# A change to a kernel

A Trainium2 kernel in raw Bass. Each change is traced through the code before it is run; then its result is given, and at the end why.

## The inputs

From the reference program:

~~~python
D_MODEL = 1024
BATCH = 1
SEQ = 512
DEPTH = 1
DEC_BATCH = 8
DEC_SEQ = 8
PAST_LEN = 2048
PAGE_SIZE = 128
M_HEADS = 4
M_HEAD_DIM = 128
M_WIDTH = M_HEADS * M_HEAD_DIM
M_CHUNK = 64
CONV_WIDTH = 4
QK_WIDTH = 2 * M_WIDTH
A_HEADS = 4
A_HEAD_DIM = 128
A_GROUP_WIDTH = A_HEADS * A_HEAD_DIM
WINDOWS = (128, 512, 2048)
DILATIONS = (1, 4, 16)
N_GROUPS = 3
A_OUT_WIDTH = A_GROUP_WIDTH
IN_SPLITS = (QK_WIDTH, M_WIDTH, M_WIDTH, M_HEADS, M_HEADS) + (A_GROUP_WIDTH,) * (3 * N_GROUPS) + (D_MODEL, D_MODEL)
D_IN = sum(IN_SPLITS)
P_HEADS = 8
P_QDIM = 256
P_HALF = P_QDIM // 2
P_NKEYS = 128
P_EXPERTS = P_NKEYS * P_NKEYS
P_TOPK = 16
P_TOKEN_BLOCK = 256
RMS_EPS = 1e-6
kernel_name = 'hybrid_mlstm_dilated_attn_peer_step'
~~~

The reference program's inputs, by name, type and shape:

~~~text
x_prompt: float32 [1, 512, 1024]
x_sample: float32 [8, 8, 1024]
cache_win0_kv: float32 [1, 8, 128, 2, 4, 128]
cache_win1_kv: float32 [1, 8, 512, 2, 4, 128]
cache_win2_kv: float32 [1, 8, 2048, 2, 4, 128]
state_mlstm_C: float32 [1, 8, 4, 128, 128]
state_mlstm_n: float32 [1, 8, 4, 128]
state_mlstm_m: float32 [1, 8, 4]
state_conv: float32 [1, 8, 3, 1024]
c_prompt: float32 [1, 1024]
c_sample: float32 [8, 1024]
w_ada: float32 [1, 1024, 6144]
b_ada: float32 [1, 6144]
g_pre1: float32 [1, 1024]
g_post1: float32 [1, 1024]
g_pre2: float32 [1, 1024]
g_post2: float32 [1, 1024]
w_in: float32 [1, 1024, 8712]
conv_w: float32 [1, 4, 1024]
conv_b: float32 [1, 1024]
b_igate: float32 [1, 4]
b_fgate: float32 [1, 4]
mh_norm_g: float32 [1, 512]
w_a: float32 [1, 512, 1024]
w_b: float32 [1, 512, 1024]
w_out: float32 [1, 1024, 1024]
peer_wq: float32 [1, 1024, 2048]
peer_k1: float32 [1, 128, 128]
peer_k2: float32 [1, 128, 128]
peer_u: float32 [1, 16384, 1024]
peer_v: float32 [1, 16384, 1024]
~~~

## The kernel

This version passes the check below. Parts that the changes do not touch are left out, as marked.

~~~python
from contextlib import ExitStack
import numpy as np
import concourse.bass as bass
from concourse import mybir
F32 = mybir.dt.float32
U32 = mybir.dt.uint32
ALU = mybir.AluOpType
ACT = mybir.ActivationFunctionType
AX = mybir.AxisListType.X
P = 128
D = 1024
KD = D // P
SEQ = 512
PT = SEQ // P
NS, LS = 8, 8
TS = NS * LS
T = SEQ + TS
TH = T // 2
H = 4
G = 3
WINDOWS = (128, 512, 2048)
DILATIONS = (1, 4, 16)
RES = (1, 4, 8)
# ... lines 24 to 26 left out
NKEYS = 128
SLOTS = PH * TOPK
# ... lines 29 to 34 left out
STEP = P + 2
NR = 3
NCH = PT + 1
def tile_rows(i):
    return P if i < PT else TS
def heads_of(i):
    return PH if i < PT else PH // 2
def tile_cols(i):
    return slice(i * P, i * P + tile_rows(i))
# ... lines 44 to 110 left out
        self.eng, self.sem, self.n = eng, sem, 0
# ... lines 112 to 115 left out
def modulated_input(nc, k, d, n, held):
# ... lines 117 to 119 left out
    with ExitStack() as ctx:
        sb = lambda n, s, dt=F32: ctx.enter_context(nc.sbuf_tensor(n, s, dt))
# ... lines 122 to 131 left out
        s_c, s_pad, s_silu, s_mm, s_part, s_fold, s_mod, s_chain, s_ident, s_const, s_x, s_sq, s_ms, s_rt, s_xn, s_tr, s_ev, s_in, s_shift = (
            k.sem("ada_" + name) for name in ("c", "pad", "silu", "mm", "part", "fold", "mod", "chain", "ident", "const", "x",
                                              "sq", "ms", "rt", "xn", "turned", "taken", "input", "shift"))
        ps = k.ps
        SAMPLE, FOLD, TURN = 2, 3, 4
        with nc.Block() as block:
# ... lines 138 to 148 left out
            def _(act):
# ... lines 150 to 164 left out
                for c in range(KD):
                    act.wait_ge(s_tr, c + 1)
                    act.activation(k.hT[:, c, 0:SEQ], ps[:, TURN + c % 4, :], ACT.Copy).then_inc(s_ev, 1)
# ... lines 168 to 176 left out
            def _(pe):
                def chunk(at):
# ... lines 179 to 186 left out
                    mm.then_inc(s_mm, 1)
# ... lines 188 to 214 left out
            def _(dve):
                chain = Chain(dve, s_chain)
                def take(at):
                    dve.wait_ge(s_mm, at + 1)
# ... lines 219 to 264 left out
class LateModulation:
    CHUNKS = 4 * D // CHUNK
    FIRST = 2 * D // CHUNK
    SLOTS = 1
    BANK = 7
    def __init__(self, nc, k, d, ctx):
        sb = lambda n, s: ctx.enter_context(nc.sbuf_tensor(n, s, F32, side="right"))
# ... lines 272 to 275 left out
        self.ready = [k.sem(f"late_w_ready{r}") for r in range(self.SLOTS)]
        self.s_mm, self.s_in, self.s_taken, self.s_rows, self.s_out = (
            k.sem("late_" + n) for n in ("mm", "in", "taken", "rows", "out"))
    def load(self, sp, chunks):
        for w in chunks:
            if w >= self.SLOTS:
                sp.wait_ge(self.s_mm, w - self.SLOTS + 1)
# ... lines 283 to 287 left out
    def product(self, pe, w):
        pe.wait_ge(self.ready[w % self.SLOTS], 16 * (w // self.SLOTS + 1))
        if w >= 4:
            pe.wait_ge(self.s_taken, w // 4)
        for c in range(KD):
            for j in range(4):
                mm = pe.matmul(self.k.ps[32 * j:32 * j + 32, self.BANK, (w % 4) * P:(w % 4 + 1) * P], self.k.cs[:, c, :],
                               self.ring[:, w % self.SLOTS, c, j * P:(j + 1) * P], start=c == 0, stop=c == KD - 1)
        mm.then_inc(self.s_mm, 1)
    def take(self, dve, half):
# ... lines 298 to 300 left out
        dve.wait_ge(self.s_mm, 4 * half + 4)
# ... lines 302 to 316 left out
def weight_ring(nc, k, name, ctx, slots, side=None):
    ring = Shared()
    ring.w = ctx.enter_context(nc.sbuf_tensor(name + "_ring", [P, slots, KD, CHUNK], F32, side=side))
    ring.ready = [k.sem(f"{name}_w_ready{r}") for r in range(slots)]
    ring.slots, ring.loaded = slots, 0
    return ring
def project(nc, k, name, rhsT, jobs, early=None, late=None, masks=None, samples=None):
# ... lines 324 to 329 left out
    with ExitStack() as ctx:
        held = early or weight_ring(nc, k, name, ctx, NR)
        wring, ready, slots = held.w, held.ready, held.slots
        s_mm, s_ev, s_half, s_whole = (k.sem(f"{name}_{n}") for n in ("mm", "taken", "half", "whole"))
        folded = [u for u, (n, j) in enumerate(units) if jobs[n][0] == "token" and j == PT]
        ps = k.ps
        with nc.Block() as block:
            @block.gpsimd
            def _(pool):
                for u in range(len(units) - 3):
                    pool.wait_ge(s_mm, u + 1)
# ... lines 341 to 344 left out
            def _(sp):
# ... lines 346 to 350 left out
                for n in range(held.loaded, len(jobs)):
                    if n >= slots:
                        sp.wait_ge(s_mm, last_unit[n - slots] + 1)
# ... lines 354 to 360 left out
            def _(pe):
                for u, (n, j) in enumerate(units):
# ... lines 363 to 367 left out
                    if u in folded:
# ... lines 369 to 373 left out
                        mm.then_inc(s_mm, 1)
# ... lines 375 to 384 left out
                    mm.then_inc(s_mm, 1)
# ... lines 386 to 388 left out
            def _(dve):
                taken = 0
                for f, u in enumerate(folded):
# ... lines 392 to 394 left out
                    dve.wait_ge(s_mm, u + 1)
                    dve.tensor_copy(samples(f), ps[TS:P, u % 2, :]).then_inc(s_half, 1)
                    dve.wait_ge(s_half, f + 1)
                    dve.tensor_tensor(samples(f), samples(f), ps[0:TS, u % 2, :], ALU.add).then_inc(s_whole, 1)
            @block.scalar
            def _(act):
                for u, (n, j) in enumerate(units):
                    if u in folded:
                        act.wait_ge(s_whole, folded.index(u) + 1)
                        act.wait_ge(s_ev, u)
                        act.sem_inc(s_ev, 1)
                        continue
                    act.wait_ge(s_mm, u + 1)
# ... lines 408 to 426 left out
class Masks:
    def __init__(self, nc, k, d, ctx):
        self.d = d
        self.tile = ctx.enter_context(nc.sbuf_tensor("pa_masks", [P, G, SEQ], F32))
        self.loaded = k.sem("pa_masks")
# ... lines 432 to 435 left out
class MlstmProjections:
    SLOTS = 2
    BANK = 6
    WIDE = CHUNK // 2
    def __init__(self, nc, k, d, m, ctx):
        self.k, self.m = k, m
        self.ring = ctx.enter_context(nc.sbuf_tensor("mp_ring", [P, self.SLOTS, KD, self.WIDE], F32))
        self.ready = [k.sem(f"mp_w_ready{r}") for r in range(self.SLOTS)]
        self.s_mm, self.s_taken = k.sem("mp_mm"), k.sem("mp_taken")
        self.weights = d["w_mlstm"]
        self.loads = 6
        self.pieces, self.last = [], []
# ... lines 448 to 451 left out
    def load(self, sp, loads):
        for n in loads:
            if n >= self.SLOTS:
                sp.wait_ge(self.s_mm, self.last[n - self.SLOTS])
            sp.dma_start(self.ring[:, n % self.SLOTS], self.weights[n]).then_inc(self.ready[n % self.SLOTS], 16)
    def product(self, pe, count):
        for u in range(self.done_pe, self.done_pe + count):
            n, j = self.pieces[u]
            if j == 0:
                pe.wait_ge(self.ready[n % self.SLOTS], 16 * (n // self.SLOTS + 1))
            if u >= 2:
                pe.wait_ge(self.s_taken, u - 1)
            w, hT, bank = self.ring[:, n % self.SLOTS], self.k.hT, self.BANK + u % 2
            for c in range(KD):
                on = dict(start=c == 0, stop=c == KD - 1)
                if n < 4:
                    mm = pe.matmul(self.k.ps[:, bank, 0:TH], w[:, c, j // 2 * P:(j // 2 + 1) * P],
                                   hT[:, c, j % 2 * TH:(j % 2 + 1) * TH], **on)
                else:
                    mm = pe.matmul(self.k.ps[0:tile_rows(j), bank, 0:self.WIDE], hT[:, c, tile_cols(j)], w[:, c, :], **on)
            mm.then_inc(self.s_mm, 1)
        self.done_pe += count
    def take(self, act, count):
        m = self.m
        for u in range(self.done_act, self.done_act + count):
            n, j = self.pieces[u]
            res = self.k.ps[:, self.BANK + u % 2, :]
            act.wait_ge(self.s_mm, u + 1)
# ... lines 480 to 487 left out
            else:
                r, first = tile_rows(j), n % 2 * H // 2
# ... lines 490 to 493 left out
def prompt_attention(nc, k, d, a, m):
    steps = [(i, h) for i in range(PT) for h in range(H)]
    N = len(steps)
    with ExitStack() as ctx:
        sb = lambda n, s, dt=F32: ctx.enter_context(nc.sbuf_tensor(n, s, dt))
# ... lines 499 to 504 left out
        s_s, s_max, s_exp, s_norm, s_t, s_te, s_pv, s_o, s_chain, s_kv = (
            k.sem("pa_" + n) for n in ("scores", "max", "exp", "norm", "turned", "turned_taken", "pv",
                                       "out", "chain", "kv"))
        ps = k.ps
# ... lines 509 to 512 left out
        with nc.Block() as block:
# ... lines 514 to 530 left out
            def _(pe):
                def scores(s):
                    i, h = steps[s]
                    if s >= 1:
                        pe.wait_ge(s_max, s)
                    for g, first, n, _ in key_cols(i):
                        mm = pe.matmul(ps[:, g, 0:n], a.qk[:, 2 * g * H + h, i * P:(i + 1) * P],
                                       a.qk[:, (2 * g + 1) * H + h, first:first + n], start=True, stop=True)
                    mm.then_inc(s_s, 1)
# ... lines 540 to 581 left out
            def _(act):
                def turned(s):
# ... lines 584 to 595 left out
                    act.activation(k.oaT[:, h, i * P:(i + 1) * P], pv, ACT.Copy).then_inc(s_o, 1)
# ... lines 597 to 604 left out
class SampleAttention:
# ... lines 606 to 612 left out
    AQ = NS // QUADS
    QT = AQ * LS
    OLD, NEW = G * P, G * TS
    SCORES, NEWS = 5, 7
    TURNED, OUT, SUMS = 5, 7, 3
    def __init__(self, nc, k, d, ctx):
        self.k, self.d = k, d
        sb = lambda n, s: ctx.enter_context(nc.sbuf_tensor(n, s, F32))
        self.ring = sb("sa_ring", [P, self.SR, len(self.UNITS[0]) * H * P])
        self.spread = sb("sa_spread", [P, self.NZ, (self.NW + 1) * self.QT])
        self.sc = sb("sa_sc", [P, self.QUADS, self.OLD + self.NEW])
# ... lines 624 to 629 left out
        self.ready = [k.sem(f"sa_ready{r}") for r in range(self.SR)]
        self.arrived = [0] * self.SR
        (self.s_zero, self.s_mask, self.s_used, self.s_spread, self.s_news, self.s_nb, self.s_exp, self.s_norm, self.s_turned,
         self.s_taken, self.s_chain, self.s_out) = (
            k.sem("sa_" + n) for n in ("zero", "mask", "used", "spread", "news", "max", "exp", "norm", "turned", "taken",
                                       "chain", "out"))
        self.jobs = [(v, s, part) for v in range(2) for s in range(NS) for part in range(self.PARTS)]
    def load(self, sp, jobs):
        d, ring = self.d, self.ring
        for n in jobs:
# ... lines 640 to 646 left out
            else:
                for g in sorted({g for g, _ in units}):
                    mine = [(u, r) for u, (g_, r) in enumerate(units) if g_ == g]
                    at, first, many = mine[0][0], mine[0][1], len(mine)
# ... lines 651 to 700 left out
    def product(self, pe, n):
        ps, QT = self.k.ps, self.QT
        v, s = divmod(n, NS)
        q = s // self.AQ
        pe.wait_ge(self.s_spread, n + 1)
        w = 0
        for part, units in enumerate(self.UNITS):
            slot = (n * self.PARTS + part) % self.SR
            self.arrived[slot] += 32 if v and part == 0 else 16
            pe.wait_ge(self.ready[slot], self.arrived[slot])
            for u, (g, r) in enumerate(units):
                last = s % self.AQ == self.AQ - 1 and r == RES[g] - 1 and (v == 0 or g == G - 1)
                for h in range(H):
                    rows = slice(h * QT, (h + 1) * QT)
                    o = ps[rows, self.OUT, q * P:(q + 1) * P] if v else ps[rows, self.SCORES + q, g * P:(g + 1) * P]
                    at = (w + 1) * QT - (s % self.AQ + 1) * LS
                    mm = pe.matmul(o, self.spread[:, n % self.NZ, at:at + QT],
                                   self.ring[:, slot, (u * H + h) * P:(u * H + h + 1) * P],
                                   start=False, stop=last, skip_group_check=True)
                    w += 1
            mm.then_inc(self.s_used, 1)
    def masked(self, dve, chain):
        smask, ps, sc, OLD, NEW = self.smask, self.k.ps, self.sc, self.OLD, self.NEW
# ... lines 724 to 743 left out
    def turn(self, pe):
        OLD, sc, ident = self.OLD, self.sc, self.k.ident
# ... lines 746 to 751 left out
    def take_new(self, act):
        ps, pN = self.k.ps, self.pN
# ... lines 754 to 756 left out
        act.activation(self.pT[:].rearrange("p a n -> p (a n)"),
                       ps[:, self.TURNED:self.TURNED + 2, :].rearrange("p b n -> p (b n)")[:, 0:self.QUADS * G * P],
                       ACT.Copy).then_inc(self.s_taken, 1)
# ... lines 760 to 769 left out
    def take_sums(self, act):
        act.wait_ge(self.s_used, 2 * NS * self.PARTS)
        act.activation(self.sc[:, 0, 0:self.QUADS * P], self.k.ps[:, self.OUT, 0:self.QUADS * P],
                       ACT.Copy).then_inc(self.s_taken, 1)
# ... lines 774 to 796 left out
def conv_and_gates(nc, k, d, m, sa):
    RAWS = NS * (CW - 1 + LS)
    with ExitStack() as ctx:
        sb = lambda n, s, dt=F32: ctx.enter_context(nc.sbuf_tensor(n, s, dt))
# ... lines 801 to 814 left out
        s_wg, ow_ready, s_om, s_ot = k.sem("cg_wg_ready"), k.sem("cg_ow_ready"), k.sem("cg_o_mm"), k.sem("cg_o_taken")
        mprev = sb("cg_mprev", [H, PT + NS])
        mlast = sb("cg_mlast", [H, PT + NS])
        s_in, s_st, s_gm, s_gt, s_lf, s_f, s_cv, s_silu, s_rows, s_exp, s_tr, s_chain, s_out, s_new, s_mn, s_sc = (
            k.sem("cg_" + n) for n in ("in", "state", "gate_mm", "gate_taken", "logf", "f_abs", "conv", "silu", "rows",
                                       "exp", "turned", "chain", "out", "new", "mnew", "kscale"))
        s_one, s_zero = k.sem("cg_act"), k.sem("cg_rows_zero")
        ps = k.ps
# ... lines 823 to 826 left out
        with nc.Block() as block:
# ... lines 828 to 851 left out
            def _(pool):
# ... lines 853 to 858 left out
                ins.then_inc(s_sc, 1)
                pool.wait_ge(s_sc, 1)
# ... lines 861 to 900 left out
            def _(act):
# ... lines 902 to 910 left out
                def output_gates(us):
                    for u in us:
# ... lines 913 to 915 left out
                        act.activation(m.o[0:r, j, o:o + WIDE], ps[0:r, 1 + u % 3, 0:WIDE], ACT.Copy).then_inc(s_ot, 1)
# ... lines 917 to 945 left out
            def _(dve):
# ... lines 947 to 973 left out
                def gate_rows():
# ... lines 975 to 979 left out
                    first = lambda t: t[:, SEQ:T].rearrange("h (s l) -> h s l", s=NS)[:, :, 0]
# ... lines 981 to 1028 left out
class Merge:
# ... lines 1030 to 1033 left out
    def __init__(self, nc, k, d, o, ctx):
        self.k, self.d, self.o = k, d, o
        self.sig = ctx.enter_context(nc.sbuf_tensor("mg_sig", [P, 2, GROUPED], F32))
        self.s_gate, self.s_branch, self.s_sig, self.s_taken, self.s_add = (
            k.sem("mg_" + n) for n in ("gate", "branch", "sigmoid", "taken", "add"))
# ... lines 1039 to 1043 left out
    def product(self, pe, t):
        k, unit = self.k, self.o.unit[:, t % 2]
        pe.wait_ge(self.o.unit_ready[t % 2], 16 * (t // 2 + 1))
        if t >= 1:
            pe.wait_ge(self.s_sig, t)
        for c in range(KD):
            mm = pe.matmul(k.ps[:, self.GATE, self.COLS], unit[:, c, :], k.hT[:, c, 0:GROUPED], start=c == 0,
                           stop=c == KD - 1)
        mm.then_inc(self.s_gate, 1)
        if t >= 1:
            pe.wait_ge(self.s_taken, t)
        src = k.oaT if self.ORDER[t] % 2 else k.hmT
        for c in range(H):
            mm = pe.matmul(k.ps[:, self.BRANCH, self.COLS], unit[:, KD + c, :], src[:, c, 0:GROUPED], start=c == 0,
                           stop=c == H - 1)
        mm.then_inc(self.s_branch, 1)
# ... lines 1060 to 1066 left out
    def take(self, dve, t):
        b, sig, merged = t % KD, self.sig[:, t % 2, :], self.o.merged
# ... lines 1069 to 1072 left out
        if t >= KD:
            dve.wait_ge(self.s_taken, t + 1)
            dve.tensor_tensor(merged[:, b, :], merged[:, b, :], sig, ALU.add).then_inc(self.s_add, 1)
def mlstm_and_merge(nc, k, d, m, sa, o):
# ... lines 1077 to 1080 left out
    with ExitStack() as ctx:
        sb = lambda n, s, dt=F32: ctx.enter_context(nc.sbuf_tensor(n, s, dt))
# ... lines 1083 to 1098 left out
        s_in, s_pre, s_e, s_w, s_s, s_mid, s_iw, s_h1, s_ms, s_rt, s_hn, s_tr, s_tt, s_c, s_vm, s_su, s_sc, s_dec, s_z, s_qm, s_out, s_chain = (
            k.sem("ml_" + n) for n in ("in", "pre", "expo", "w", "s", "mid", "inter", "sum", "ms", "root", "h", "turned",
                                       "turned_taken", "state", "vmask", "seq_update", "seq_state", "decayed", "zero",
                                       "qmask", "out", "chain"))
        ps = k.ps
# ... lines 1104 to 1106 left out
        LAST_HEAD = {INTRA: (0, 0), INTER: (4, 0), NEXT: (0, STEP)}
        def summed(bank, h, r):
            bank, o = (bank, h * STEP) if h < H - 1 else LAST_HEAD[bank]
# ... lines 1110 to 1112 left out
        with nc.Block() as block:
            @block.sync
            def _(sp):
# ... lines 1116 to 1132 left out
                for q in range(4):
                    n, half = divmod(q, 2)
                    cs = slice(half * KD // 2, (half + 1) * KD // 2)
                    sp.dma_start(o.w[:, n, cs, :], d["w_out"][n][:, cs, :]).then_inc(o.s_w[n], 16)
# ... lines 1137 to 1143 left out
                sp.wait_ge(s_sc, 1 + H)
# ... lines 1145 to 1172 left out
            def _(pe):
                def scores(c):
                    r, cols = tile_rows(c), tile_cols(c)
                    if c >= 1:
                        pe.wait_ge(s_c, c)
                        pe.wait_ge(s_iw, c)
                        pe.wait_ge(s_h1, c)
                    for h in range(H):
                        o = h * P
                        pe.transpose(ps[0:r, 0, o:o + P], m.qk[:, H + h, cols], k.ident[:])
                        pe.matmul(ps[0:r, 1, o:o + r], k.sel[:, o:o + r], m.M[:, cols], start=True, stop=True)
                        mm = pe.matmul(ps[0:r, 2, o:o + r], m.qk[:, H + h, cols], m.qk[:, h, cols],
                                       start=True, stop=True)
                    mm.then_inc(s_pre, 1)
# ... lines 1187 to 1213 left out
                def update(h):
                    if h >= 2:
                        pe.wait_ge(s_sc, h)
# ... lines 1217 to 1228 left out
                for c in range(1, NCH):
                    scores(c)
                    turn(c - 1)
                    if c == LAST:
                        pe.wait_ge(s_tt, GROUP)
# ... lines 1234 to 1256 left out
            def _(act):
# ... lines 1258 to 1260 left out
                for c in range(NCH):
# ... lines 1262 to 1265 left out
                    ins.then_inc(s_w, 1)
# ... lines 1267 to 1282 left out
                    act.activation(rt[0:r], ms[0:r], ACT.Sqrt).then_inc(s_rt, 1)
# ... lines 1284 to 1292 left out
            def _(dve):
# ... lines 1294 to 1297 left out
                for c in range(NCH):
# ... lines 1299 to 1306 left out
                    dve.wait_ge(s_w, c + 1)
# ... lines 1308 to 1358 left out
                dve.tensor_tensor(n0, n0, ps[:, 0, 0:H * NS].rearrange("p (h s) -> p h s", h=H), ALU.add).then_inc(s_sc, 1)
                for h in range(H):
# ... lines 1361 to 1365 left out
                    ins.then_inc(s_sc, 1)
# ... lines 1367 to 1369 left out
GROUP = 2
GROUPED = GROUP * P
# ... lines 1372 to 1376 left out
QUERY_BANK, SCORE_BANK, SUM_BANK, SIDE_BANK = 0, 1, 2, 6
# ... lines 1378 to 1400 left out
def side_tile(g):
    i, step = divmod(g - SIDE_FIRST - 3 * (2 * KD - SIDE_EARLY) - 2 * KD, 14)
    return (i + GROUP, step) if 0 <= i < NCH - GROUP else None
# ... lines 1404 to 1417 left out
def output_and_experts(nc, k, d, e, front):
    with ExitStack() as ctx:
        sb = lambda n, s, dt=F32: ctx.enter_context(nc.sbuf_tensor(n, s, dt))
# ... lines 1421 to 1425 left out
        s_mm, s_sq, s_ms, s_rt, s_y1, s_x1, s_h2, s_tr, s_tt = (
            k.sem("op_" + n) for n in ("mm", "square", "ms", "root", "taken", "x1", "h2", "turned", "turned_taken"))
        keysT = sb("pr_keysT", [P, 2, NKEYS])
        sc = sb("pr_sc", [P, 2, 2, NKEYS])
# ... lines 1430 to 1437 left out
        part = sb("pr_part", [P, 2, TOPK], U32)
        partf = sb("pr_partf", [P, 2, TOPK])
        hot = placed(nc, "pr_hot", [P, 2, TOPK, TOPK], k.keep + 4 * WIDE * P)
        pick = sb("pr_pick", [P, 2, TOPK])
# ... lines 1442 to 1447 stand in the diff
        dots = sb("pr_dots", [P, WIDE])
        gel = sb("pr_gel", [P, WIDE])
        coef = sb("pr_coef", [P, WIDE])
        diag = placed(nc, "pr_diag", [P, WIDE, P], k.keep)
# ... lines 1452 to 1455 left out
        arrived = [k.sem(f"pr_row{r}") for r in range(WIDE)]
        s_keys, s_in, s_q, s_qt, s_sc, s_sct, s_nt, s_ex, s_idx, s_dot, s_gel, s_dg, s_v, s_cf, s_fsq, s_fms, s_frt, s_ft, s_y, s_out, s_chain, s_act = (
            k.sem("pr_" + n) for n in ("keys", "in", "query", "query_taken", "scores", "scores_taken", "top", "exp",
                                       "routed", "dots", "gelu", "diag", "values", "coef", "sum_square", "sum_ms",
                                       "sum_root", "sum_taken", "y", "out", "chain", "act"))
        s_gate, s_sig, s_branch, s_taken, s_add, s_out_mm, s_yT = (
            k.sem("side_" + n) for n in ("gate", "sigmoid", "branch", "taken", "add", "mm", "taken_rows"))
        side_sig = front.sig
        ps = k.ps
# ... lines 1465 to 1468 left out
        def query_of(i, f):
            if i == PT:
                return e.later[f]
            return e.first[:, f % 4, i % GROUP * P:(i % GROUP + 1) * P]
        with nc.Block() as block:
            @block.sync
            def _(sp):
                sp.dma_start(e.x1[:, 0:GROUP, :], d["x_prompt"][0:GROUPED].rearrange("(t p) n -> p t n", p=P)).then_inc(
                    front.s_x, 16)
                for j in range(3):
                    sp.dma_start(front.rows_p[:, j, :], d["rows"][0, (0, 2, 1)[j]].partition_broadcast(P)).then_inc(
                        front.s_r, 16)
                load_query_weights(sp, d, e, 0)
                sp.dma_start(keysT[:], d["keysT"]).then_inc(s_keys, 16)
                sp.wait_ge(s_q, query_count(1, 0))
                load_query_weights(sp, d, e, 1)
                for u in range(SIDE_EARLY):
                    sp.wait_ge(s_branch, u + 1)
                    sp.dma_start(front.unit[:, u], d["w_merge"][u + 2]).then_inc(front.unit_ready[u], 16)
                for g in range(PER * FINAL[PT]):
# ... lines 1489 to 1493 left out
                    if unit and unit[1] == 1:
                        u = unit[0] + 2
                        sp.wait_ge(s_branch, unit[0] + 1)
                        if u < 2 * KD:
                            sp.dma_start(front.unit[:, u % 2], d["w_merge"][u]).then_inc(front.unit_ready[u % 2], 16)
                        else:
                            sp.dma_start(front.unit[:, u % 2, 0:KD, :], d["w_out_b"][u - 2 * KD]).then_inc(
                                front.unit_ready[u % 2], 16)
                    feature = side_product(g)
                    if feature is not None and feature + 2 < KD:
                        sp.wait_ge(s_out_mm, feature + 1)
                        sp.dma_start(front.unit[:, feature % 2, 0:KD, :], d["w_out_b"][feature + 2]).then_inc(
                            front.unit_ready[feature % 2], 16)
                    if feature == KD - 1:
                        sp.wait_ge(s_out_mm, KD)
                        for j in range(3):
                            for s in range(NS):
                                sp.dma_start(front.rows_s[s * LS:(s + 1) * LS, j, :],
                                             d["rows"][1 + s, (0, 2, 1)[j]].partition_broadcast(LS)).then_inc(front.s_rs, 16)
                    tile = side_tile(g)
                    if tile and tile[1] == 0:
                        i = tile[0]
                        sp.wait_ge(s_mm, i + 1)
                        src = d["x_prompt"][i * P:(i + 1) * P] if i < PT else d["x_sample"]
                        sp.dma_start(e.x1[0:tile_rows(i), i, :], src).then_inc(front.s_xr[i - GROUP], 16)
# ... lines 1519 to 1529 left out
                    else:
                        sp.dma_start(d["y_s"], e.x1[0:TS, i, :]).then_inc(s_out, 16)
                sp.wait_ge(s_out, 16 * NCH)
                sp.wait_ge(k.s_roll, 16 * k.n_rolls)
# ... lines 1534 to 1540 stand in the diff
                            pool.wait_ge(s_mm, GROUP)
                        if n == GROWN:
                            pool.wait_ge(s_q, query_count(ROUNDS, 0))
                        if in_front(n) >= 0:
                            pool.wait_ge(s_v, in_front(n) + 1)
# ... lines 1546 to 1549 left out
            def _(pe):
                def query(r, piece):
# ... lines 1552 to 1554 left out
                    pe.wait_ge(s_qt, query_count(r, piece))
# ... lines 1556 to 1562 left out
                def scores(b):
                    i, h = BLOCKS[b]
                    r = tile_rows(i)
                    pe.wait_ge(s_qt, 2 if b == 0 else query_count(round_of(b) + 1, 0))
                    if b >= 1:
                        pe.wait_ge(s_sct, b)
                    for half in range(2):
                        for o, head in ((0, h),) if i < PT else ((0, h), (TS, h + PH // 2)):
# ... lines 1571 to 1586 stand in the diff
                                          e.h2[0:r, i, c * P:(c + 1) * P], k.ident[0:r, 0:r])
                    mm.then_inc(s_tr, 1)
                def rest_gate(u):
                    pe.wait_ge(front.unit_ready[u % 2], 16 * (KD + u // 2 + 1))
                    if u >= 1:
                        pe.wait_ge(s_sig, u)
                    for c in range(KD):
                        mm = pe.matmul(ps[:, SIDE_BANK, 0:REST], front.unit[:, u % 2, c, :], k.hT[:, c, rest_cols],
                                       start=c == 0, stop=c == KD - 1)
                    mm.then_inc(s_gate, 1)
                def rest_branch(u):
                    if u >= 1:
                        pe.wait_ge(s_taken, u)
                    src = k.oaT if u % 2 else k.hmT
                    for c in range(H):
                        mm = pe.matmul(ps[:, SIDE_BANK + 1, 0:REST], front.unit[:, u % 2, KD + c, :], src[:, c, rest_cols],
                                       start=c == 0, stop=c == H - 1)
                    mm.then_inc(s_branch, 1)
                def rest_product(f):
                    pe.wait_ge(front.unit_ready[f % 2], 16 * (2 * KD + f // 2 + 1))
# ... lines 1607 to 1611 left out
                    for c in range(KD):
                        mm = pe.matmul(ps[:, SIDE_BANK + f % 2, 0:REST], front.unit[:, f % 2, c, :], front.rest[:, c, :],
                                       start=c == 0, stop=c == KD - 1)
                    mm.then_inc(s_out_mm, 1)
                def rest_rows(i):
                    r = tile_rows(i)
                    pe.wait_ge(s_yT, KD)
                    if i > GROUP:
                        pe.wait_ge(s_tt, i)
                    for c in range(KD):
# ... lines 1622 to 1644 stand in the diff
                        pe.wait_ge(s_ft, i - GROUP + 1)
                    for q in range(PER):
                        for j in range(q * BATCH, (q + 1) * BATCH):
                            n = b * TOPK + j
                            pe.wait_ge(s_dg, n + 1)
                            for half in range(2):
                                o = D + half * CHUNK
                                mm = pe.matmul(ps[0:r, bank + half, :], diag[:, slot(n), 0:r],
# ... lines 1653 to 1655 left out
                        if q == SCORE and b + 2 < len(BLOCKS):
                            scores(b + 2)
# ... lines 1658 to 1663 left out
                        if unit and unit[1] == 1:
                            rest_branch(unit[0])
# ... lines 1666 to 1673 left out
            def _(act):
                chain = Chain(act, s_act)
                def query_taken(r, piece):
                    cols, f = query_span(r, piece), 2 * (r % PH) + piece % 2
                    act.wait_ge(s_q, query_count(r, piece) + 1)
                    if r < PH:
                        ins = act.activation(e.first[:, f % 4, cols], ps[:, QUERY_BANK, 0:cols.stop - cols.start], ACT.Copy)
                    else:
                        act.activation(e.first[:, f % 4, :], ps[:, QUERY_BANK, 0:GROUPED], ACT.Copy)
                        ins = act.activation(e.later[f], ps[:, QUERY_BANK, GROUPED:REST], ACT.Copy)
                    ins.then_inc(s_qt, 1)
                def scores_taken(b):
                    act.wait_ge(s_sc, b + 1)
                    if b >= 2:
                        act.wait_ge(s_idx, b - 1)
                    act.activation(sc[:, b % 2].rearrange("p a n -> p (a n)"), ps[:, SCORE_BANK, 0:2 * P],
                                   ACT.Copy).then_inc(s_sct, 1)
# ... lines 1691 to 1693 left out
                def square(i):
                    r, bank = tile_rows(i), SUM_BANK + 2 * (i % GROUP)
# ... lines 1696 to 1698 left out
                    for half in range(2):
                        chain.step(act.activation(fy[0:r, 0:CHUNK], ps[0:r, bank + half, :], ACT.Square,
                                                  accum_out=fss[0:r, half:half + 1]))
                    act.sem_inc(s_fsq, 1)
                def root(i):
                    r = tile_rows(i)
                    act.wait_ge(s_fms, i + 1)
                    act.activation(frt[0:r], fms[0:r], ACT.Sqrt).then_inc(s_frt, 1)
                def diags(b, q):
                    i = BLOCKS[b][0]
                    r, n = tile_rows(i), b * TOPK + q * BATCH
# ... lines 1710 to 1712 left out
                    act.wait_ge(s_idx, b + 1)
                    act.wait_ge(s_gel, n // BATCH + 1)
                    for j in range(BATCH):
                        at = q * BATCH + j
                        act.activation(coef[:, o + j:o + j + 1], gel[:, o + j:o + j + 1], ACT.Copy,
                                       scale=wgt[:, b % 4, at:at + 1]).then_inc(s_cf, 1)
                    for j in range(BATCH):
                        act.wait_ge(s_cf, n + j + 1)
                        act.activation(diag[:, o + j, 0:r], k.ident[:] if i < PT else k.fold[:], ACT.Copy,
                                       scale=coef[:, o + j:o + j + 1]).then_inc(s_dg, 1)
                def product_squares(i):
                    r, bank = tile_rows(i), 2 * i if i < GROUP else SIDE_BANK
                    act.wait_ge(s_mm, i + 1)
                    for n in range(2):
                        chain.step(act.activation(e.h2[0:r, i, 0:CHUNK], ps[0:r, bank + n, :], ACT.Square,
                                                  accum_out=ss[0:r, 0, i, n:n + 1]))
                    act.sem_inc(s_sq, 1)
                def trunk_square(i):
                    r = tile_rows(i)
                    act.wait_ge(s_x1, i + 1)
                    act.activation(e.h2[0:r, i, :], e.x1[0:r, i, :], ACT.Square,
                                   accum_out=ss[0:r, 1, i, 0:1]).then_inc(s_sq, 1)
                def norm_root(i, which):
                    r = tile_rows(i)
                    act.wait_ge(s_ms, 2 * i + which + 1)
                    act.activation(rt[0:r, which, i:i + 1], ms[0:r, which, i:i + 1], ACT.Sqrt).then_inc(s_rt, 1)
                def turned(i):
                    r, bank = tile_rows(i), 4 + 2 * i if i < GROUP else SIDE_BANK
                    act.wait_ge(s_tr, i + 1)
                    src = ps[:, bank:bank + 2, :].rearrange("p b (c t) -> p (b c) t", t=P)
                    act.activation(e.h2T[:, :, tile_cols(i)], src[:, :, 0:r], ACT.Copy).then_inc(s_tt, 1)
                def rest_sigmoid(u):
                    act.wait_ge(s_gate, u + 1)
                    if u >= 2 and u % 2 == 0:
                        act.wait_ge(s_taken, u - 1)
                    if u >= 3 and u % 2 == 1:
                        act.wait_ge(s_add, u // 2)
                    act.activation(side_sig[u % 2], ps[:, SIDE_BANK, 0:REST], ACT.Sigmoid).then_inc(s_sig, 1)
                def rest_copied(f):
                    act.wait_ge(s_out_mm, f + 1)
# ... lines 1753 to 1758 stand in the diff
                norm_root(0, 1)
# ... lines 1760 to 1766 stand in the diff
                rest_sigmoid(1)
                norm_root(1, 0)
                trunk_square(1)
                norm_root(1, 1)
                turned(1)
                query_taken(0, 2)
                query_taken(0, 3)
                scores_taken(1)
                for b, (i, h) in enumerate(BLOCKS):
                    for q in range(PER):
                        if b == 0 and q == FIRST_ROUTE:
                            route_exp(1)
                        if q == SCORED and b + 2 < len(BLOCKS):
                            scores_taken(b + 2)
# ... lines 1781 to 1788 left out
                        if query_piece(g - 2):
                            query_taken(*query_piece(g - 2))
# ... lines 1791 to 1810 left out
            def _(dve):
                chain = Chain(dve, s_chain)
                def top16(values, rest_, out, index):
                    chain.step(dve.max(out[:, 0:8], values))
                    dve.max_index(index[:, 0:8], out[:, 0:8], values)
                    chain.step(dve.match_replace(rest_, out[:, 0:8], values, NEG))
# ... lines 1817 to 1826 stand in the diff
                                                 broadcast_mid(val[:, 1, :], TOPK, 1), ALU.add))
                    flat = cand[:].rearrange("p a b -> p (a b)")
                    chain.step(top16(flat, crest[:].rearrange("p a b -> p (a b)"), top[:], pos[:]))
                    dve.tensor_scalar(ntop[:], top[:, 0:1], -1.0, None, ALU.mult).then_inc(s_nt, 1)
# ... lines 1831 to 1833 left out
                    for half in range(2):
                        ins = dve.tensor_tensor(hot[:, half], broadcast_mid(partf[:, half, :], TOPK, 2),
                                                broadcast_mid(k.iota[:], TOPK, 1), ALU.is_equal)
                    chain.step(ins)
                    for half in range(2):
                        ins = dve.tensor_tensor(hot[:, half], hot[:, half], broadcast_mid(indf[:, half, :], TOPK, 1),
                                                ALU.mult)
# ... lines 1841 to 1847 stand in the diff
                    dve.wait_ge(s_idx, b + 1)
                def dots_of(b, q):
                    for j in range(BATCH):
                        n = b * TOPK + q * BATCH + j
# ... lines 1852 to 1857 left out
                def mean(i):
                    r = tile_rows(i)
# ... lines 1860 to 1862 left out
                def finish(i):
                    r, kind, bank = tile_rows(i), int(i == PT), SUM_BANK + 2 * (i % GROUP)
# ... lines 1865 to 1868 left out
                    for half in range(2):
                        o = slice(half * CHUNK, (half + 1) * CHUNK)
                        ins = dve.scalar_tensor_tensor(fy[0:r, o], ps[0:r, bank + half, :], frs[0:r],
# ... lines 1872 to 1875 left out
                def product_mean(i):
                    r = tile_rows(i)
# ... lines 1878 to 1881 left out
                def trunk_of(i):
                    r, rows, bank = tile_rows(i), front.rows_s if i == PT else front.rows_p, 2 * i if i < GROUP else SIDE_BANK
# ... lines 1884 to 1886 left out
                    for n in range(2):
                        cols = slice(n * CHUNK, (n + 1) * CHUNK)
                        ins = dve.scalar_tensor_tensor(y[:, cols], ps[0:r, bank + n, :], rs[0:r, 0, i:i + 1],
# ... lines 1890 to 1893 left out
                def trunk_mean(i):
                    r = tile_rows(i)
# ... lines 1896 to 1898 left out
                def input_of(i):
                    r, rows = tile_rows(i), front.rows_s if i == PT else front.rows_p
# ... lines 1901 to 1906 left out
                def rest_merged(u):
                    dst = side_sig[1] if u % 2 else front.rest[:, u // 2, :]
                    dve.wait_ge(s_sig, u + 1)
                    dve.wait_ge(s_branch, u + 1)
                    dve.tensor_tensor(dst, ps[:, SIDE_BANK + 1, 0:REST], side_sig[u % 2], ALU.mult).then_inc(s_taken, 1)
# ... lines 1912 to 1915 left out
                dve.wait_ge(front.s_x, 16)
                dve.wait_ge(front.s_r, 16 * 3)
# ... lines 1918 to 1928 left out
                for b in range(len(BLOCKS)):
                    for q in range(PER):
# ... lines 1931 to 1946 left out
                        if tile and tile[1] == 6:
                            dve.wait_ge(front.s_xr[tile[0] - GROUP], 16)
                            if tile[0] == PT:
                                dve.wait_ge(front.s_rs, 16 * 3 * NS)
# ... lines 1951 to 1958 left out
def build(nc, d):
    with ExitStack() as ctx:
        sb = lambda n, s, dt=F32, c=ctx: c.enter_context(nc.sbuf_tensor(n, s, dt))
# ... lines 1962 to 1967 left out
        k.sem = early_sem
        k.ps = ctx.enter_context(nc.psum_tensor("ps", [P, 8, 512], F32))
# ... lines 1970 to 1973 left out
        k.iota = sb("iota", [P, TOPK])
# ... lines 1975 to 1981 left out
        with ExitStack() as att, ExitStack() as beside:
# ... lines 1983 to 1990 left out
            with ExitStack() as pa:
# ... lines 1992 to 2000 left out
                o.merged = ctx.enter_context(nc.sbuf_tensor("merged", [P, KD, GROUPED], F32, side="right"))
# ... lines 2002 to 2010 left out
            k.sem = lambda n: ctx.enter_context(nc.semaphore(n))
# ... lines 2012 to 2014 left out
            o.s_w = [k.sem(f"op_w{n}") for n in range(2)]
            o.unit_ready = [k.sem(f"side_unit_ready{u}") for u in range(2)]
# ... lines 2017 to 2025 left out
            m.s_const, m.s_new, m.s_o = k.sem("m_const"), k.sem("m_new_out"), k.sem("m_output_gate")
# ... lines 2027 to 2034 left out
        e.wq_ready = k.sem("pr_wq_ready")
        e.first = trunk[:, 0:4, 0:GROUPED]
# ... lines 2037 to 2044 left out
        o.s_xr = [k.sem(f"op_x{i}") for i in range(GROUP, NCH)]
        o.s_r, o.s_x, o.s_rs = k.sem("op_rows"), k.sem("op_x"), k.sem("op_sample_rows")
        output_and_experts(nc, k, d, e, o)
def kernel(**inputs):
# ... lines 2049 to 2110 left out
    d["rows"] = nc.dram_tensor("rows", (NC, 4, D), F32, kind="Internal").ap()
# ... lines 2112 to 2130 left out
~~~

## The check

Each version is built for the chip and then run in the instruction-level simulator with its race detector on. The run must end, and the outputs must be finite and agree with the reference within bounds. A version can fail by a data race, a semaphore race, a deadlock, NaN or inf, wrong values, a read of memory that it has not written, or a refusal by the build. The simulator fills memory that was never written with NaN and refuses most reads of bytes that still belong to an earlier tile.

## Change 1, to the kernel above

~~~diff
--- before.py
+++ after.py
@@ -1442,6 +1442,9 @@
         ntop = sb("pr_ntop", [P, 1])
         ex = sb("pr_ex", [P, TOPK])
         exs = sb("pr_exs", [P, 1])
+        warm = sb("op_warm", [P, 1])
+        s_half, s_half_taken, s_picked = k.sem("pr_half_scores"), k.sem("pr_half_taken"), k.sem("pr_picked")
+        HALF_BANKS = (SCORE_BANK, 4)
         rex = sb("pr_rex", [P, 1])
         idx = sb("pr_idx", [P, 4, TOPK], U32)
         wgt = sb("pr_wgt", [P, 4, TOPK])
@@ -1534,7 +1537,7 @@
             @block.gpsimd
             def _(pool):
                 for b in range(len(BLOCKS)):
-                    pool.wait_ge(s_idx, b + 1)
+                    pool.wait_ge(s_picked, b + 1)
                     for j in range(TOPK):
                         n = b * TOPK + j
                         if n == 0:
@@ -1571,16 +1574,21 @@
                             mm = pe.matmul(ps[o:o + r, SCORE_BANK, half * P:(half + 1) * P], query_of(i, 2 * head + half),
                                            keysT[:, half, :], start=True, stop=True)
                     mm.then_inc(s_sc, 1)
-                def product(i):
-                    for n in range(2):
-                        if i == 0:
-                            pe.wait_ge(front.s_w[n], 32)
-                        for c in range(KD):
-                            mm = pe.matmul(ps[:, 2 * i + n, :], front.merged[:, c, tile_cols(i)], front.w[:, n, c, :],
-                                           start=c == 0, stop=c == KD - 1)
-                    mm.then_inc(s_mm, 1)
+                def first_scores(half):
+                    pe.wait_ge(s_qt, half + 1)
+                    mm = pe.matmul(ps[:, HALF_BANKS[half], 0:P], query_of(0, half), keysT[:, half, :], start=True, stop=True)
+                    mm.then_inc(s_half, 1)
+                    if half:
+                        pe.wait_ge(s_half_taken, 2)
+                        pe.sem_inc(s_sc, 1)
+                def product(i, n, first, last):
+                    for c in range(first, last):
+                        mm = pe.matmul(ps[:, 2 * i + n, :], front.merged[:, c, tile_cols(i)], front.w[:, n, c, :],
+                                       start=c == 0, stop=c == KD - 1)
+                    if (n, last) == (1, KD):
+                        mm.then_inc(s_mm, 1)
                 def turn(i):
-                    r, bank = tile_rows(i), 4 + 2 * i if i < GROUP else SIDE_BANK
+                    r, bank = tile_rows(i), 4 if i < GROUP else SIDE_BANK
                     pe.wait_ge(s_h2, i + 1)
                     for c in range(KD):
                         mm = pe.transpose(ps[:, bank + c // 4, (c % 4) * P:(c % 4) * P + r],
@@ -1622,23 +1630,28 @@
                         mm = pe.transpose(ps[0:r, SIDE_BANK + c // 4, (c % 4) * P:(c % 4 + 1) * P], e.x1[:, i, c * r:(c + 1) * r],
                                           k.ident[:])
                     mm.then_inc(s_mm, 1)
-                product(0)
-                product(1)
+                for n in range(2):
+                    pe.wait_ge(front.s_w[n], 32)
+                    product(0, n, 0, KD)
+                product(1, 0, 0, KD)
+                product(1, 1, 0, KD // 2)
                 turn(0)
+                product(1, 1, KD // 2, KD)
                 pe.wait_ge(s_tt, 1)
+                pe.wait_ge(s_keys, 16)
                 query(0, 0)
                 query(0, 1)
-                pe.wait_ge(s_keys, 16)
-                scores(0)
+                first_scores(0)
+                first_scores(1)
                 rest_gate(0)
                 rest_branch(0)
                 rest_gate(1)
+                rest_branch(1)
                 turn(1)
                 pe.wait_ge(s_tt, 2)
                 query(0, 2)
                 query(0, 3)
                 scores(1)
-                rest_branch(1)
                 for b, (i, h) in enumerate(BLOCKS):
                     r, bank = tile_rows(i), SUM_BANK + 2 * (i % GROUP)
                     if i >= GROUP and h == 0:
@@ -1753,6 +1766,7 @@
                     src, n = ps[:, SIDE_BANK + f % 2, :], REST - TS
                     act.activation(e.x1[:, GROUP:PT, f * P:(f + 1) * P], src[:, 0:n].rearrange("p (t n) -> p t n", n=P), ACT.Copy)
                     act.activation(e.x1[:, PT, f * TS:(f + 1) * TS], src[:, n:REST], ACT.Copy).then_inc(s_yT, 1)
+                act.activation(warm[:], k.iota[:, 0:1], ACT.Sqrt)
                 product_squares(0)
                 norm_root(0, 0)
                 trunk_square(0)
@@ -1760,7 +1774,11 @@
                 turned(0)
                 query_taken(0, 0)
                 query_taken(0, 1)
-                scores_taken(0)
+                for half in range(2):
+                    act.wait_ge(s_half, half + 1)
+                    act.activation(sc[:, 0, half, :], ps[:, HALF_BANKS[half], 0:P], ACT.Copy).then_inc(s_half_taken, 1)
+                act.wait_ge(s_sc, 1)
+                act.sem_inc(s_sct, 1)
                 product_squares(1)
                 rest_sigmoid(0)
                 route_exp(0)
@@ -1817,10 +1835,13 @@
                     chain.step(dve.max(out[:, 8:16], rest_))
                     return dve.max_index(index[:, 8:16], out[:, 8:16], rest_)
                 def route(b):
-                    dve.wait_ge(s_sct, b + 1)
+                    if b:
+                        dve.wait_ge(s_sct, b + 1)
                     if b >= 4:
                         dve.wait_ge(s_v, (b - 3) * TOPK)
                     for half in range(2):
+                        if b == 0:
+                            dve.wait_ge(s_half_taken, half + 1)
                         chain.step(top16(sc[:, b % 2, half, :], rest[:], val[:, half, :], ind[:, half, :]))
                     dve.tensor_copy(indf[:], ind[:])
                     chain.step(dve.tensor_tensor(cand[:], broadcast_mid(val[:, 0, :], TOPK, 2),
@@ -1841,7 +1862,7 @@
                     chain.step(ins)
                     chain.step(dve.tensor_reduce(pick[:], hot[:], AX, ALU.add))
                     dve.scalar_tensor_tensor(idx[:, b % 4, :], pick[:, 0, :], float(NKEYS), pick[:, 1, :],
-                                             ALU.mult, ALU.add)
+                                             ALU.mult, ALU.add).then_inc(s_picked, 1)
                     dve.wait_ge(s_ex, b + 1)
                     chain.step(dve.reciprocal(rex[:], exs[:]))
                     dve.tensor_scalar(wgt[:, b % 4, :], ex[:], rex[:], None, ALU.mult).then_inc(s_idx, 1)
~~~

### Trace

1. The hunks in order.
 - Adds `warm` [P,1], semaphores `s_half`, `s_half_taken` and `s_picked`, and `HALF_BANKS = (1, 4)`.
 - Pool waits on `s_picked` instead of `s_idx`.
 - PE gains `first_scores`, `product` is cut into chunk ranges, and `turn(i)` takes bank 4 for both i = 0 and i = 1, where it was `4 + 2 * i`.
 - The PE prologue is reordered: the second half of product(1,1) follows turn(0), `s_keys` is waited on earlier, and `rest_branch(1)` moves in front of `turn(1)`.
 - ACT gains a Sqrt into `warm`, and two half copies plus a `sem_inc` on `s_sct` replace `scores_taken(0)`.
 - DVE `route(0)` waits on `s_half_taken` per half, and the `idx` write increments `s_picked`.

2. `warm`: does anything read it, or is its source unwritten? `act.activation(warm[:], k.iota[:, 0:1], ACT.Sqrt)` writes a [P,1] tile that no printed line reads. `k.iota` is allocated in `build` and is read in `route` by DVE without a printed wait, so its writer belongs to an earlier stage; that line is left out. The tile itself is 4 bytes per partition.

3. `s_picked`: can Pool read `idx` early? The increment rides on the `scalar_tensor_tensor` that writes `idx[:, b % 4, :]`, and Pool waits for b+1: 1 at b=0, 2 at b=1, one per block to the end. Overwriting slot b%4 at b=4 still waits `s_v >= 16`, which is (4-3)*16. Pool now starts before `wgt` is written, but `wgt` is read by ACT `diags`, which keeps `act.wait_ge(s_idx, b + 1)`. `pick` is chained before the write, so `hot` has been consumed by then. This closes.

4. `product` in pieces: does splitting break the accumulation? For i=1, n=1 the first call runs c=0..3 into bank 3 with start at c=0, and the second runs c=4..7 with stop at c=7. Between them `turn(0)` writes banks 4 and 5 only. The Trainium skill says a `first_mm` clears bits over its own 2 KiB bank, so bank 3 keeps its bits. `s_mm` increments only when (n, last) == (1, 8): once for i=0 and once for i=1, as before. `turn(0)` waits `s_h2 >= 1`, while ACT's `product_squares(1)` comes after `turned(0)`, so tile 0 does not need `s_mm` 2 on ACT.

5. `first_scores`: is bank 1 or bank 4 still in use? Bank 1 held product(0,1). PE has passed `s_tt >= 1`, which follows h2 of tile 0 and hence its normalised product. Bank 4 held turn(0), which `turned(0)` read before raising `s_tt`. half=0 waits `s_qt >= 1` and half=1 waits 2, matching `query_taken(0,0)` and `(0,1)`. ACT copies each half after `s_half` 1 and 2, PE waits `s_half_taken >= 2`, then raises `s_sc` to 1. ACT waits for that and raises `s_sct` to 1. `scores(1)` waits `s_sct >= 1` and `scores_taken(1)` waits `s_sc >= 2`, so the counts agree. DVE `route(0)` waits 1 and 2 for `sc[:,0,half,:]`, and `scores_taken(2)` waits `s_idx >= 1` before reusing the slot. The PE `sem_inc` is a sequencer operation, but both score matmuls have already been confirmed by `s_half_taken`. This closes.

6. `rest_branch(1)` earlier: it waits `s_taken >= 1`, which `rest_merged(0)` raises after reading bank 7. The order of that call in the DVE prologue is left out, so a cycle cannot be decided. Its output goes to bank 7, columns 0:320, since REST = 576 - 256 = 320.

7. `turn(1)`: which banks are written, and which are read back? PE now computes `bank = 4`, so the eight transposes go to `ps[:, 4 + c // 4, ...]`: banks 4 (c=0..3) and 5 (c=4..7), then `s_tr` becomes 2. The ACT consumer `turned(i)` is printed as `r, bank = tile_rows(i), 4 + 2 * i if i < GROUP else SIDE_BANK`. For i=0 this gives 4, which agrees with PE. For i=1 it gives 6, and `src = ps[:, bank:bank + 2, :]` is banks 6 and 7. Does the diff alter that line? The hunk at 1622 ends with offset +13, and the next hunk is 1753 to 1766, also +13. `turned` stands between them with no hunk, so it is unchanged.

8. What banks 6 and 7 hold at that moment: `rest_gate(1)` wrote bank 6 columns 0:320 and `rest_branch(1)` wrote bank 7 columns 0:320, both earlier on PE than `turn(1)`. Columns 320:512 hold leftovers of earlier stages. With r=128, `e.h2T[:, :, 128:256]` receives all eight 128-column pieces of this gate and branch data instead of the transposed h2 of tile 1. These are ordinary finite matmul results. No later line printed rewrites these h2T columns, and `query(0,2)` follows `s_tt >= 2`.

9. Is the misread also an unordered access? PE's writes to banks 6 and 7 precede `s_tr` 2, and the next PE use follows the wait `s_tt >= 2`, so writes are ordered against the read. DVE's `rest_merged(1)` reads bank 7 once `s_sig` and `s_branch` reach 2, with no printed link to ACT's `turned(1)`. The Trainium skill states that a ScalarE read and a VectorE read of one bank and quadrant can collide. The DVE prologue order that decides whether they overlap is left out, so this is possible rather than certain.

10. Consequence: prompt tile 1 (tokens 128 to 255) gets queries from gate and branch products, so its top-16 keys and expert weights are unrelated to the reference, while its residual path stays finite. The gathered indices still come from 128-wide top-k positions, so they stay in range. The expert contribution to that tile's output is wrong on every schedule.

11. Weighing: the bank mismatch between `turn(1)` and `turned(1)` is certain. A bank 7 read collision between ACT and DVE is possible, and a hang through `s_taken` cannot be decided. The forecast is a run that ends with finite but wrong outputs.

Verdict before the run: it gives wrong values (chance of passing: 4 in 100).

### Result

The version failed with a data race.

~~~text
PsumBankConflict: PSUM bank conflict (core 0): Activation READ(ps) and the earlier DVE READ(ps) both use PSUM bank 7, partitions 0-31, and nothing orders them: the earlier instruction is DVE instruction #597 and engine Activation is only synchronized with DVE instructions through #596.
Prior Instruction I-13550 : DVE TensorTensor wait:S[side_branch]>=2 out=[dt.float32@x1_set+2368:[[5120, 128], [1, 320]]] in=[dt.float32@ps_set+3584:[[4096, 128], [1, 320]], dt.float32@x1_set+2368:[[5120, 128], [1, 320]]] op=AluOpType.mult  update:S[side_taken]++1
Current Instruction I-10164 : ACT Activation wait:S[op_turned]>=2 out=[dt.float32@trunk_set+4736:[[9216, 128], [576, 8], [1, 128]]] in=[dt.float32@ps_set+3072:[[4096, 128], [1, 1024]], 0, 1, 0] func=ActivationFunctionType.Copy  update:S[op_turned_taken]++1
~~~

## Trying a fix

Steps 7 and 9 hold it: Activation's I-10164 at `ps_set+3072` (6·512), 1024 columns, is `turned(1)` on banks 6 and 7; DVE's I-13550 (#597) at `ps_set+3584` (7·512) is `rest_merged(1)`. `turned` must follow `turn` to bank 4; moving `turn` back would undo the change.

~~~diff
--- before.py
+++ after.py
@@ -1751,5 +1751,5 @@
                     act.activation(rt[0:r, which, i:i + 1], ms[0:r, which, i:i + 1], ACT.Sqrt).then_inc(s_rt, 1)
                 def turned(i):
-                    r, bank = tile_rows(i), 4 + 2 * i if i < GROUP else SIDE_BANK
+                    r, bank = tile_rows(i), 4 if i < GROUP else SIDE_BANK
                     act.wait_ge(s_tr, i + 1)
                     src = ps[:, bank:bank + 2, :].rearrange("p b (c t) -> p (b c) t", t=P)
~~~

`turned(1)` now reads banks 4 and 5, which `turn(1)` writes before `s_tr` reaches 2, so the bank 7 conflict and the wrong h2T both go. Bank 4's earlier users are closed by `s_tt >= 1` and `s_half_taken >= 2`; tile 1's sums come after `s_tt >= 2`. No count or space changes. The run already passed `rest_branch(1)`, so a hang there is excluded; the earlier Pool start against left-out lines is the main remaining risk. Chance of passing: 88 in 100.

The patched version passed the check.

The run confirms that the one-line patch cures the fault: ACT now reads the banks that `turn(1)` writes, so the misread goes together with the conflict (the patched version was not run on a chip). It adds no wait and gives up nothing of the change; `rest_branch(1)` stays in front of `turn(1)`. No other printed place repeats the stale bank expression. Moving `turn` back would undo only its bank choice, not the whole change; `turn(1)` would then write bank 7 with nothing to order it after `rest_merged(1)`, so `rest_branch(1)` would have to move back as well, or PE wait for `s_taken >= 2` before `turn(1)`.

## Why change 1 failed

The rule is the Trainium skill's PSUM page: ScalarE and VectorE reads that overlap on one bank and quadrant raise `PSUM_COLLISION` and mostly return wrong data. Before the change, `rest_branch(1)` followed `pe.wait_ge(s_tt, 2)`, so `s_branch` reached 2 only after the ACT read had finished. A chip would give wrong results: even without overlap, `h2T` for tile 1 would take gate and branch products and leftovers (not run).

The trace in hindsight. Step 11 forecast the wrong failure, and step 9 stopped short. Step 9 named the exact pair on bank 7, then left it "possible rather than certain" because the DVE prologue order "that decides whether they overlap" is left out. The checker asks only whether something orders the two reads, not whether they overlap in time.

The printed code settles one direction. In the kernel before the change `rest_merged(1)` came after `turned(1)`, so anything `turned(1)` depended on could not depend on `rest_merged(1)`, or that kernel would have hung. The diff leaves the order of the DVE prologue's calls alone, and the new PE path to `turn(1)` adds the waits `s_half_taken >= 2`, met by ACT's two half copies, and `s_taken >= 1`, met by `rest_merged(0)`. So the ACT read does not wait for the DVE read.

Whether an earlier DVE call made `rest_merged(1)` wait for `turned(1)` rests on lines left out; the message answers it, since the DVE read ran first. Hence no order exists in either direction, and the race is met before any output is compared.

The wrong values of steps 7, 8 and 10 would follow from the same bank mismatch (not run); the patched version has neither fault. The open hang of step 6 did not occur in the patched version, which keeps that PE order. The failing run could already exclude it up to `turned(1)`, whose wait on `s_tr` is met only after PE has issued `rest_branch(1)`.

To carry over. When a PSUM bank is renumbered, check that writer and reader compute the same bank. When a PE product is moved ahead of a wait, check that any two accesses by different engines to one bank and quadrant are still ordered. Two unordered reads there by different engines already fail the check, before wrong values are compared.
